# A change to a kernel

A Trainium2 kernel in raw Bass. Each change is traced through the code before it is run; then its result is given, and at the end why.

## The inputs

From the reference program:

~~~python
D_MODEL = 2048
BATCH = 1
SEQ = 256
DEPTH = 1
GRID_W = 64
D_MIX = D_MODEL
NH_A = 4
DH_A = D_MIX // 2 // NH_A
W_A = NH_A * DH_A
NH_B = 8
DH_B = (D_MIX - W_A) // NH_B
W_B = NH_B * DH_B
CHUNK = 64
WIN_ROWS_MAX = 8
WIN_COLS = 16
D_FF = ((8 * D_MODEL // 3 + 255) // 256) * 256
CONV_W = 3
N_MOD = 6
N_GATES = 4 * NH_A
IN_SIZES = (W_A, W_A, W_A, W_A, N_GATES, W_B, W_B, W_B)
IN_COLS = sum(IN_SIZES)
IN_SPLITS = tuple(int(s) for s in np.cumsum(IN_SIZES)[:-1])
EPS = 1e-6
HEAD_DIM = 64
A_Q_HEADS = 16
A_KV_HEADS = 4
A_GROUP = A_Q_HEADS // A_KV_HEADS
WINDOW = 128
B_HEADS = 16
BLOCK = 128
D_FF_2 = ((8 * D_MODEL // 3 + 255) // 256) * 256
A_Q_W = A_Q_HEADS * HEAD_DIM
A_KV_W = A_KV_HEADS * HEAD_DIM
B_W = B_HEADS * HEAD_DIM
IN_SPLITS_2 = (A_Q_W, A_KV_W, A_KV_W, B_W, B_W, B_W, D_MODEL, D_MODEL)
IN_WIDTH = sum(IN_SPLITS_2)
IN_OFFSETS = tuple(int(o) for o in np.cumsum(IN_SPLITS_2)[:-1])
_drawn_inputs = setup_inputs
def setup_inputs(seed=0):
    out = dict(first_inputs(seed))
    for name, value in second_inputs(seed + 1).items():
        if name != "x":
            out[name + "_2"] = value
    return out
def setup_inputs(seed=0):
    import zlib
    import numpy as np
    out = dict(_drawn_inputs(seed))
    spreads = {}
    factors = {'g_norm1': 7.778,
     'g_head_a': 8.0,
     'rpb': 8.0,
     'g_norm2': 7.418,
     'conv_b': 8.0,
     'norm_mix_g_2': 5.243,
     'sink_logits_2': 20.412,
     'norm_ffn_g_2': 4.088,
     'norm_final_g_2': 7.626}
    for name, (base, spread) in spreads.items():
        noise = np.random.default_rng([zlib.crc32(name.encode()), seed]).standard_normal(out[name].shape)
        drawn = base * np.exp(spread * noise) if base else spread * noise
        out[name] = __import__('jax').numpy.asarray(drawn.astype(out[name].dtype))
    for name, factor in factors.items():
        out[name] = (out[name] * factor).astype(out[name].dtype)
    return out
~~~

## The kernel

This version passes the check below. Parts that the changes do not touch are left out, as marked.

~~~python
from contextlib import ExitStack
import concourse.bass as bass
from concourse import mybir
F32 = mybir.dt.float32
F32R = mybir.dt.float32r
I32 = mybir.dt.int32
ALU = mybir.AluOpType
ACT = mybir.ActivationFunctionType
AX_X = mybir.AxisListType.X
P = 128
S = 256
ST = S // P
CW = 512
KB = 2
RING = 4
NEG = -1e30
EPS = 1e-6
# ... lines 18 to 23 left out
        self.kts = kts or w.shape[0] // P
        self.nb = self.kts // KB
        self.chunks, self.block0, self.chunk0 = chunks, block0, chunk0
        self.col0, self.col_e, self.col_i, self.rot = col0, col_e, col_i, rot
        assert (2 * self.nb) % RING == 0 and block0 % RING == 0
    def block(self, i, e, j):
        return self.block0 + e * self.nb + j + i * (2 * self.nb)
    def kt(self, j):
        return self.k0 + (j + self.rot) % self.nb * KB
    def slot(self, e, j):
        return (e * self.nb + j) % RING
# ... lines 35 to 40 left out
    def bank(self, e):
        return (self.chunk0 + e) % 2
    def col(self, i, e):
        return self.col0 + e * self.col_e + i * self.col_i
def walk(eng, chunks, step, cut=0, peel=False):
# ... lines 46 to 68 left out
def two_blocks(nc, x, c, w_ada, b_ada, g_norm1, w_in, b_gates, g_head_a, rpb, w_out, g_norm2, w_up,
               conv_w, conv_b, w_down, g_final, norm_mix_g_2, w_in_2, sink_logits_2, w_branch_a_2,
               w_branch_b_2, w_out_2, norm_ffn_g_2, w_ffn_in_2, w_ffn_down_2, norm_final_g_2, out):
    D = x.shape[2]
    DT = D // P
    F = w_down.shape[1]
# ... lines 75 to 77 left out
    WA = HA * DA
    HB = rpb.shape[1]
    RR, RC = rpb.shape[2], rpb.shape[3]
# ... lines 81 to 84 left out
    HS, HK, DH = 16, 4, 64
# ... lines 86 to 92 left out
    def gemm(w, chunks, col0=0, col_e=CW, col_i=2 * CW, rot=0, k0=0, kts=None):
        last = gemms[-1] if gemms else None
# ... lines 95 to 103 left out
    g_out = gemm(w_out, D // CW, rot=WA // P // KB)
    g_up = gemm(w_up, 2 * F // CW, col_e=F, col_i=CW)
    g_down = gemm(w_down, D // CW)
    N_QKV2 = HS * DH + 2 * HK * DH + 3 * HS * DH
# ... lines 108 to 113 left out
    g_down2 = gemm(w_ffn_down_2, D // CW)
    ctx = ExitStack()
    def sb(name, shape, dt=F32, scope=ctx):
        return scope.enter_context(nc.sbuf_tensor(name, shape, dt))
    def sem(name):
        return ctx.enter_context(nc.semaphore(name))
    with ctx:
        stat = sb("stat", [P, 16])
        rstd = sb("rstd", [P, 6, ST])
        rows2 = sb("rows2", [P, ST])
        ssq = sb("ssq", [P, ST, 4])
        c_act = sb("c_act", [P, DT])
        hcol = sb("hcol", [P, 3, 8])
        bg = sb("bg", [HA, 4])
        raw = sb("raw", [P, RING, KB, CW])
        w_hi = sb("w_hi", [P, RING, KB, CW], F32R)
        w_lo = sb("w_lo", [P, RING, KB, CW], F32R)
# ... lines 131 to 136 stand in the diff
        diag = sb("diag", [P, ST, P])
        vcol = sb("vcol", [P, 3, 104])
        junk = sb("junk", [P, CW])
        mod = sb("mod", [P, 4, DT])
# ... lines 141 to 150 left out
        ga1 = ada_sum[:, 0:2, :].rearrange("p a b -> p (a b)")
# ... lines 152 to 155 left out
        srow = sb("srow", [2 * DT, P], scope=s1)
# ... lines 157 to 179 left out
        xt1 = proj[:, :, QB0 + WA:QB0 + 2 * WA].rearrange("p t (b n) -> p b t n", b=2)
# ... lines 181 to 189 left out
        hf_ff = ff[:, 0].rearrange("p b (a s) -> p b a s", a=2)
        g4 = ff[:, 1].rearrange("p t (a s) -> p (t a) s", a=2)
        s2.close()
        s3 = ExitStack()
        proj2 = sb("proj2", [P, ST, N_QKV2], scope=s3)
        gates2 = sb("gates2", [P, ST, 2 * D], scope=s3)
# ... lines 196 to 201 stand in the diff
        s4.close()
        gp = [ctx.enter_context(nc.psum_tensor(f"gp{i}", [P, ST, CW], F32)) for i in range(2)]
        tp = ctx.enter_context(nc.psum_tensor("tp", [P, 4, CW], F32))
        raw_landed = [sem(f"raw_landed{i}") for i in range(RING)]
        hi_ready = sem("hi_ready")
        lo_ready = sem("lo_ready")
        block_used = sem("block_used")
        drained = [sem(f"drained{i}") for i in range(ST)]
        ada1_landed = [sem(f"ada1_landed{i}") for i in range(8)]
        ada_landed = [sem(f"ada_landed{i}") for i in range(AR)]
        ada_summed = sem("ada_summed")
# ... lines 213 to 220 left out
        mod_sum = sem("mod_sum")
        mod_rows = sem("mod_rows")
        mod_ready = sem("mod_ready")
# ... lines 224 to 237 left out
        x_final = sem("x_final")
        sq_ready = sem("sq_ready")
        ms_ready = sem("ms_ready")
        rms_ready = sem("rms_ready")
        rows_ready = sem("rows_ready")
# ... lines 243 to 248 stand in the diff
        dve_chain = sem("dve_chain")
        pool_chain = sem("pool_chain")
        gt_ready = sem("gt_ready")
        gl_ln = sem("gl_ln")
# ... lines 253 to 306 left out
        o2_hi = sem("o2_hi")
        o2_lo = sem("o2_lo")
        sk_z = sem("sk_z")
# ... lines 310 to 315 stand in the diff
        sk_a = sem("sk_a")
        sk_mask = sem("sk_mask")
        sig_ready = sem("sig_ready")
        merged = sem("merged")
        gained = sem("gained")
        final_rstd = sem("final_rstd")
        half_out = [sem(f"half_out{i}") for i in range(2 * ST)]
        out_landed = sem("out_landed")
# ... lines 324 to 328 left out
        PART3 = PART2 + 6 * DT
# ... lines 330 to 354 left out
        NP8 = DT // 2
        HB_NORM0, HB_ML, HB_NORM1, HB_NORM2 = 0, NP8, NP8 + 4, 2 * NP8 + 4
# ... lines 357 to 361 left out
        SK1 = SK0 + 9
# ... lines 363 to 377 left out
        SW = carve(7424, 64).rearrange("p (b a n) -> p b a n", b=2, a=4)
        LL = carve(4096, 768).rearrange("p (b n) -> p b n", b=2)
        SP_ = carve(4864, 768).rearrange("p (b n) -> p b n", b=2)
# ... lines 381 to 385 left out
        TRI = gate2[:, 256:384]
# ... lines 387 to 394 left out
        SW_N = S + P
        def chain(sem_, eng):
            count = [0]
            def link(ins):
                count[0] += 1
                ins.then_inc(sem_, 1)
                eng.wait_ge(sem_, count[0])
            return link
        block = ctx.enter_context(nc.Block())
        @block.sync
        def _(sp):
# ... lines 406 to 412 left out
            def prime(g):
                for j in range(RING):
                    load(g, 0, 0, j)
# ... lines 416 to 445 left out
            def stream(g, nxt=None):
                def step(i, e, first):
                    for j in range(g.nb):
                        if not (first and j < RING):
                            load(g, i, e, j)
                walk(sp, g.chunks, step)
                if nxt:
                    prime(nxt)
# ... lines 454 to 461 stand in the diff
        @block.gpsimd
        def _(pool):
            link = chain(pool_chain, pool)
# ... lines 465 to 472 left out
            nc.gpsimd.memset(ones[:, :], 1.0).then_inc(const_ready, 1)
# ... lines 474 to 604 left out
        def _(act):
            link = chain(act_chain, act)
            def split(g, i, e, j):
                b, s = g.block(i, e, j), g.slot(e, j)
                act.wait_ge(raw_landed[s], 16 * (g.turn(i, e, j) + 1))
                if not isinstance(b, int) or b >= RING:
                    act.wait_ge(block_used, b - (RING - 1))
                nc.scalar.copy(w_hi[:, s], raw[:, s]).then_inc(hi_ready, 1)
            def prime(g, js=range(RING)):
                for j in js:
                    split(g, 0, 0, j)
            def stream(g, drain, side=None, each=None, nxt=None, tail=None, unrolled=False, peel=False,
                       ahead=RING):
                def step(i, e, first):
                    for j in range(g.nb):
                        if not (first and j < ahead):
                            split(g, i, e, j)
                        if j == RING - 1 and not first:
                            drain(i if e else i - 1, 1 - e)
                        if each:
                            each(i, e, j, first)
                    if side and not first and e == 0:
                        side(i - 1)
                if unrolled:
                    walk_unrolled(act, g.chunks, step)
                else:
                    walk(act, g.chunks, step, peel=peel)
                if nxt:
                    prime(nxt, range(RING - 1 if tail else RING))
                if tail:
                    chunk_done(g, (g.chunks - 1) // 2, (g.chunks - 1) % 2)
                    tail()
                    prime(nxt, (RING - 1,))
                drain((g.chunks - 1) // 2, (g.chunks - 1) % 2)
            def chunk_done(g, i, e):
                act.wait_ge(block_used, g.done(i, e))
# ... lines 641 to 646 left out
            def square(n, c, x_ready):
                for t in range(ST):
                    x_ready(t)
                    if c == 0 and n and t == 0:
                        act.wait_ge(ms_ready, n)
                    k = 4 * ST * n + c * ST + t
                    if k:
                        act.wait_ge(sq_ready, k)
                    nc.scalar.activation(junk[:, :], xres[:, t, c * CW:(c + 1) * CW], ACT.Square,
                                         accum_out=ssq[:, t, c:c + 1]).then_inc(sq_ready, 1)
            def root(n):
                act.wait_ge(ms_ready, n + 1)
                nc.scalar.activation(stat[:, 4:6], stat[:, 2:4], ACT.Sqrt).then_inc(rms_ready, 1)
            def added(g, c, done0):
                return lambda t: act.wait_ge(x_final, done0 + ST * c + t + 1)
            def drained_to(g, c):
                return lambda t: act.wait_ge(drained[t], g.chunk0 + c + 1)
            def high_affine(kps):
                for kp in kps:
                    act.wait_ge(mod_ready, kp // 4 + 1)
                    act.wait_ge(xt_ready, HB_NORM0 + kp + 1)
                    if kp >= 2:
                        act.wait_ge(h_ready, HB_NORM0 + kp - 1)
                    for a in range(2):
                        kt = 2 * kp + a
                        last = nc.scalar.activation(hf[:, kp % 2, a], tp[:, kp % 4, a * S:(a + 1) * S],
                                                    ACT.Identity, bias=mod[:, 0, kt:kt + 1],
                                                    scale=mod[:, 1, kt:kt + 1])
# ... lines 675 to 686 stand in the diff
                    src = tp[:, kp % 4, :].rearrange("p (a s) -> p a s", a=2)
                    if scale is None:
                        last = nc.scalar.copy(dst[:, 2 * kp:2 * kp + 2, :], src)
                    else:
                        for a in range(2):
                            kt = 2 * kp + a
                            last = nc.scalar.activation(dst[:, kt, :], src[:, a], ACT.Identity,
                                                        scale=scale[:, kt:kt + 1])
                    last.then_inc(h_high, 1)
# ... lines 696 to 878 left out
            def out_each(i, e, j, first):
                if first and j in (4, 5):
                    high_direct(HB_ML, (0, 1) if j == 4 else (2, 3), h_hi, vcol[:, 0, VC["ghead"]:VC["ghead"] + 8])
                quarter1(i, e, j, first)
            act.preload_act_table(ACT.Sqrt)
# ... lines 884 to 890 stand in the diff
                    for t in range(ST):
                        act.wait_ge(drained[t], g_up.chunk(i, e))
                        nc.scalar.copy(ff[:, 0, t, :], gp[g_up.bank(e)][:, t, :]).then_inc(drained[t], 1)
# ... lines 894 to 944 left out
            def mixers(k):
# ... lines 946 to 950 left out
                if SW0 <= k < SK0:
                    h = k - SW0
                    if h < HS:
# ... lines 954 to 960 left out
                        nc.scalar.activation(SW[:, h % 2, 3, 0:2], SW[:, h % 2, 1, 0:2], ACT.Exp,
                                             bias=sink[:, h:h + 1]).then_inc(sw_exp, 1)
                    h = k - SW0 - 2
                    if 0 <= h < HS:
# ... lines 965 to 967 left out
                        nc.scalar.copy(PTS[h % 4], tp[:, 2, 0:SW_N]).then_inc(sw_ptc, 1)
                    h = k - SW0 - 4
                    if 0 <= h < HS and h % 2:
                        act.wait_ge(o2_mm, h + 1)
                        nc.scalar.copy(OA[:, h // 8, (h // 2) % 4], tp[:, 3, 0:S]).then_inc(o2_out, 1)
                if SK0 <= k < SK0 + 8:
                    n = k - SK0
                    act.wait_ge(q2_t, 6 + n + 1)
                    src = tp[:, n % 4, :].rearrange("p (a s) -> p a s", a=2)
                    if n < 4:
                        nc.scalar.copy(Q2[:, 2 * n:2 * n + 2], src).then_inc(q2_c, 1)
# ... lines 979 to 984 stand in the diff
                        if h >= 2:
                            act.wait_ge(sk_lb, h - 1)
                        link(nc.scalar.activation(LL[:, h % 2], tp[:, h % 2, 0:SW_N], ACT.Abs))
                        link(nc.scalar.activation(LL[:, h % 2], LL[:, h % 2], ACT.Exp, scale=-1.0))
                        nc.scalar.activation(LL[:, h % 2], LL[:, h % 2], ACT.Ln, bias=1.0).then_inc(sk_l, 1)
                    h = k - SK1 - 2
                    if 0 <= h < HS:
                        act.wait_ge(sk_arg, h + 1)
                        if h >= 4:
                            act.wait_ge(o2_mm, HS + h - 3)
# ... lines 995 to 1031 left out
            def drain_gate(i, e):
                if e == 0:
                    chunk_done(g_up2, i, e)
                    for t in range(ST):
                        act.wait_ge(drained[t], g_up2.chunk(i, e))
                        act.wait_ge(rows_ready, 2)
                        nc.scalar.activation(ff[:, 0, t, :], gp[g_up2.bank(e)][:, t, :], ACT.Silu,
                                             scale=rstd[:, 4, t:t + 1]).then_inc(drained[t], 1)
            def swiglu_side(i):
                act.wait_ge(ff_t, i + (g_up.chunks // 2 + 1))
                nc.scalar.copy(a_hi[:, bass.ds(i * 4, 4), :], tp[:, 0:2, :].rearrange(
                    "p a (b s) -> p (a b) s", b=2)).then_inc(ff_hi, 1)
            stream(g_up2, drain_gate, side=swiglu_side, each=root4, nxt=g_down2)
            def x_down2(c_):
                return drained_to(g_down2, c_)
            act.preload_act_table(ACT.Sqrt)
            quarter5 = quarter(5, g_down2, x_down2)
            def down2_each(i, e, j, first):
                if first and j == 4:
# ... lines 1051 to 1089 stand in the diff
            def transpose_x(n, kps, full0):
                pe.wait_ge(diag_ready, ST * (n + 1))
                for kp in kps:
                    if kp >= 4:
                        pe.wait_ge(h_full, full0 + kp - 3)
                    for a in range(2):
                        kt = 2 * kp + a
                        for t in range(ST):
# ... lines 1098 to 1107 stand in the diff
                    if kp >= 4:
                        pe.wait_ge(h_ready, base + kp - 3)
                    for a in range(2):
                        kt = 2 * kp + a
                        for t in range(ST):
                            if ready:
                                ready(t)
# ... lines 1115 to 1127 stand in the diff
            def sum_broadcast(src, bank):
                for q in range(4):
                    last = mm(bank(q), ones[:, :], src[:, q * CW:(q + 1) * CW],
                              start=True, stop=True)
# ... lines 1132 to 1295 left out
            def mixed_ready(j):
                if j < 4:
                    pe.wait_ge(na_lo, j + 1)
                else:
                    pe.wait_ge(h_ready, HB_ML + j - 3)
            def out_each(i, e, j, first):
                if first and j in (1, 2):
                    pe.wait_ge(ml_out, j)
                    transpose_in(HB_ML, (0, 1) if j == 1 else (2, 3), proj, 0)
                if first and j == 6:
                    pe.wait_ge(ada_summed, PART2C)
                    pe.wait_ge(h_ready, HB_ML + 4)
# ... lines 1308 to 1318 stand in the diff
                for b in range(2):
                    for f in range(4):
                        for t in range(ST):
                            o = (f % 2) * S + t * P
# ... lines 1323 to 1329 stand in the diff
                    if j == 3 and not first:
                        transpose_in(base, (2 * c_, 2 * c_ + 1), xres, 0, x_ready(c_))
                return each
# ... lines 1333 to 1337 left out
            def x_down(c_):
                return lambda t: pe.wait_ge(x_final, ST * (g_out.chunks + c_) + t + 1)
# ... lines 1340 to 1363 left out
            def mixers(k):
# ... lines 1365 to 1420 left out
                if SK1 <= k < SK_END:
                    h = k - SK1
                    if h < HS and h % 2 == 0:
# ... lines 1424 to 1430 left out
                        for u in range(2):
                            last = mm(tp[:, u, S:SW_N], K2[half(u), h // 2, P:S], Q2[half(u), h // 2, P:S],
                                      start=True, stop=True)
# ... lines 1434 to 1447 stand in the diff
                        outputs(HS, h // 2, (VS2 + (h - 1) * DH, VS2 + h * DH), (AAS[(h - 1) % 4], AAS[h % 4]))
            stream(g_in2b, h_hi, h_lo, 0, lambda j: None, each=at(g_in2b, mixers), unrolled=True)
            stream(g_bra, h_hi, h_lo, 0, lambda j: pe.wait_ge(o2_lo, j + 1))
# ... lines 1451 to 1456 left out
            stream(g_brb, h_hi, h_lo, WA // P, lambda j: pe.wait_ge(o2_lo, g_bra.nb + j + 1), each=merge_each)
# ... lines 1458 to 1465 left out
            def pair_up2(i):
                for t in range(ST):
                    pe.wait_ge(drained[t], g_up2.chunk(i, 1) + 1)
# ... lines 1469 to 1473 left out
                last.then_inc(ff_t, 1)
            stream(g_up2, h_hi, h_lo, 0, h_pairs(HB_NORM3), pair_up2, each=late(HB_NORM3, x_out2))
            def last_pair2(i, e, j, first):
# ... lines 1477 to 1483 stand in the diff
            V = nc.vector
            def split(g, i, e, j):
                s = g.slot(e, j)
                dve.wait_ge(hi_ready, g.block(i, e, j) + 1)
                V.tensor_tensor(w_lo[:, s], raw[:, s], w_hi[:, s].bitcast(F32), ALU.subtract
                                ).then_inc(lo_ready, 1)
            def prime(g, js=range(RING)):
# ... lines 1491 to 1497 stand in the diff
                            before(i, e, j, first)
                        if not (first and j < ahead):
                            split(g, i, e, j)
                        if j == RING - 1 and not first:
                            drain(i if e else i - 1, 1 - e)
                        if each:
                            each(i, e, j, first)
                        if early and (first or extra):
                            early(i, e, j, first)
                    if side and not first and e == 0:
                        side(i - 1)
                if unrolled:
                    walk_unrolled(dve, g.chunks, step)
# ... lines 1511 to 1517 stand in the diff
                drain((g.chunks - 1) // 2, (g.chunks - 1) % 2)
                if drain_first:
                    prime(nxt, (RING - 1,))
            def chunk_done(g, i, e):
                dve.wait_ge(block_used, g.done(i, e))
            def nothing(i, e):
                pass
            def drain_proj(g, dst, col0):
                def drain(i, e):
                    chunk_done(g, i, e)
# ... lines 1528 to 1538 stand in the diff
                for t in range(ST):
                    V.tensor_scalar(diag[:, t, :], ident[:, :], rstd[:, n, t:t + 1], None, ALU.mult
                                    ).then_inc(diag_ready, 1)
# ... lines 1542 to 1547 stand in the diff
                for kp in range(NP8):
                    dve.wait_ge(xt_ready, base + kp + 1)
                    if kp >= 2:
                        dve.wait_ge(h_ready, base + kp - 1)
                    for a in range(2):
                        kt = 2 * kp + a
                        last = V.tensor_scalar(buf[:, kp % 2, a], tp[:, kp % 4, a * S:(a + 1) * S],
                                               scale[:, kt:kt + 1], shift[:, kt:kt + 1], ALU.mult, ALU.add)
# ... lines 1556 to 1561 stand in the diff
            def low_direct(base, kps, hi, lo, scale=None):
                for kp in kps:
                    dve.wait_ge(h_high, base + kp + 1)
                    src = tp[:, kp % 4, :].rearrange("p (a s) -> p a s", a=2)
# ... lines 1566 to 1568 left out
                    else:
                        for a in range(2):
                            kt = 2 * kp + a
# ... lines 1572 to 1794 left out
            def drain_o(i, e):
                if e == 0:
                    copy_o(i, e)
                else:
                    gate_heads(1, lambda t: dve.wait_ge(drained[t], g_out.chunk0))
            stream(g_in_o, drain_o, each=in_o_each, before=at(g_in_o, neighbours_before), nxt=g_out,
# ... lines 1801 to 1814 stand in the diff
                            dve.wait_ge(drained[t], g.chunk0 + c_ + 1)
                            xs = xres[:, t, bass.ds(g.col(i, e), CW)]
                            V.tensor_tensor(xs, xs, buf[:, e, t, :], ALU.add).then_inc(x_final, 1)
                return drain
            def spread(dst, b0):
                for b in range(2):
                    V.tensor_copy(dst[:, b * 2 * CW:(b + 1) * 2 * CW],
                                  tp[:, 2 * b:2 * b + 2, :].rearrange("p t n -> p (t n)")).then_inc(mod_ready, 1)
                dve.wait_ge(mod_ready, b0 + 2)
            def out_each(i, e, j, first):
# ... lines 1825 to 1828 left out
                if 8 * c_ + j in OUT_ADA:
                    p = OUT_ADA.index(8 * c_ + j)
                    a = PART2C + p
                    dve.wait_ge(ada_landed[ada_slot(a)], ada_count(a))
                    dve.wait_ge(ada_summed, a - 3 if p >= 4 else PART2B)
                    add_ada(None, ada_ring[:, ada_slot(a), :], K1 + p // 4, acc[:, p % 4, :])
# ... lines 1835 to 1849 stand in the diff
                    chunk_done(g_up, i, e)
                    for t in range(ST):
                        dve.wait_ge(drained[t], g_up.chunk(i, e))
                        V.tensor_copy(ff[:, 1, t, :], gp[g_up.bank(e)][:, t, :]).then_inc(drained[t], 1)
# ... lines 1854 to 1959 left out
            def mixers_before(k):
# ... lines 1961 to 1976 left out
                if SK1 <= k < SK_END:
                    h = k - SK1 - 2
                    if 0 <= h < HS:
# ... lines 1980 to 1985 stand in the diff
                    if h < HS:
                        sw = SW[:, h % 2]
                        dve.wait_ge(sw_exp, h + 1)
# ... lines 1989 to 2033 left out
            def drain_add(g):
                def drain(i, e):
                    chunk_done(g, i, e)
                    for t in range(ST):
                        xs = xres[:, t, bass.ds(g.col(i, e), CW)]
                        V.tensor_tensor(xs, gp[g.bank(e)][:, t, :], xs, ALU.add).then_inc(drained[t], 1)
                return drain
# ... lines 2041 to 2053 left out
            def swiglu_side(i):
                dve.wait_ge(ff_hi, i + (g_up.chunks // 2 + 1))
                sl = bass.ds(i * 4, 4)
                V.tensor_tensor(a_lo[:, sl, :], tp[:, 0:2, :].rearrange("p b (a s) -> p (b a) s", a=2),
                                a_hi[:, sl, :].bitcast(F32), ALU.subtract).then_inc(ff_lo, 1)
            stream(g_up2, drain_up, side=swiglu_side, each=rows3, nxt=g_down2)
            def gain(c_):
                for t in range(ST):
                    dve.wait_ge(sq_ready, 4 * ST * 5 + ST * c_ + t + 1)
                    xs = xres[:, t, c_ * CW:(c_ + 1) * CW]
                    V.tensor_tensor(xs, xs, gate2[:, c_ * CW:(c_ + 1) * CW], ALU.mult).then_inc(gained, 1)
            def gain_each(i, e, j, first):
                if first and j == 4:
                    swiglu_side(g_up2.chunks // 2 - 1)
                if j == 9 and not first:
# ... lines 2069 to 2082 stand in the diff
        "norm_final_g_2"]
def kernel(**inputs):
    import numpy as _np
    import concourse.bacc as _bacc
# ... lines 2087 to 2100 left out
~~~

## The check

Each version is built for the chip and then run in the instruction-level simulator with its race detector on. The run must end, and the outputs must be finite and agree with the reference within bounds. A version can fail by a data race, a semaphore race, a deadlock, NaN or inf, wrong values, a read of memory that it has not written, or a refusal by the build. The simulator fills memory that was never written with NaN and refuses most reads of bytes that still belong to an earlier tile. The race detector takes semaphore waits and drains, with what follows from them, as order. Queue order serves between TensorE's matmuls and transposes, except in the row-tile case below; on another engine it does not order a compute instruction's write after an earlier compute instruction's read, whatever the distance. It also counts as data races, when nothing orders them, two engines on one PSUM bank and 32-partition quadrant, reads included; two matmuls from different row tiles of one tiling mode into one bank and quadrant; and two Pool instructions in which different Q7 cores both read or both write the same 16 partitions, the cores being counted from each operand's start partition. A wait on an engine's compute instruction covers its earlier compute instructions. Most reads of SBUF or PSUM bytes last written under another tensor's name are refused, padding included.

## Change 1, to the kernel above

~~~diff
--- before.py
+++ after.py
@@ -131,6 +131,10 @@
         xres = sb("xres", [P, ST, D])
         h_hi = sb("h_hi", [P, DT, S], F32R)
         h_lo = sb("h_lo", [P, DT, S], F32R)
+        sg = ExitStack()
+        sb("before_sp_hi", [P, 1152], scope=sg)
+        sp_hi = sb("sp_hi", [P, 2, 384], F32R, scope=sg)
+        sg.close()
         gate2 = sb("gate2", [P, D])
         ident = sb("ident", [P, P])
         ones = sb("ones", [P, P])
@@ -196,6 +200,12 @@
         tmp = sb("tmp", [P, 7488], scope=s3)
         sink = sb("sink", [P, HS], scope=s3)
         s3.close()
+        s5 = ExitStack()
+        sb("before_sp_lo", [P, ST * (N_QKV2 + 2 * D) + 4864], scope=s5)
+        sp_lo = sb("sp_lo", [P, 2, 384], F32R, scope=s5)
+        tri_r = sb("tri_r", [P, P], F32R, scope=s5)
+        one_r = sb("one_r", [P, P], F32R, scope=s5)
+        s5.close()
         s4 = ExitStack()
         m_hi = sb("m_hi", [P, DT, S], F32R, scope=s4)
         m_lo = sb("m_lo", [P, DT, S], F32R, scope=s4)
@@ -243,6 +253,7 @@
         diag_ready = sem("diag_ready")
         xt_ready = sem("xt_ready")
         h_full = sem("h_full")
+        first_rows = sem("first_rows")
         h_high = sem("h_high")
         h_ready = sem("h_ready")
         act_chain = sem("act_chain")
@@ -310,6 +321,9 @@
         sk_l = sem("sk_l")
         sk_sp = sem("sk_sp")
         sk_lb = sem("sk_lb")
+        sk_hi = sem("sk_hi")
+        sk_lo = sem("sk_lo")
+        sk_tri = sem("sk_tri")
         sk_suf = sem("sk_suf")
         sk_arg = sem("sk_arg")
         sk_exp = sem("sk_exp")
@@ -454,8 +468,8 @@
             for g, nxt in zip(gemms[1:], gemms[2:]):
                 stream(g, nxt)
             stream(g_down2)
-            for t, q in ((0, 0), (1, 0), (0, 1), (1, 1)):
-                sp.wait_ge(half_out[2 * t + q], 1)
+            for t, q in ((0, 0), (0, 1), (1, 1)):
+                sp.wait_ge(half_out[2 * t + q], 1 + q)
                 sp.dma_start(out[0, t * P:(t + 1) * P, q * (D // 2):(q + 1) * (D // 2)],
                              xres[:, t, q * (D // 2):(q + 1) * (D // 2)]).then_inc(out_landed, 16)
             sp.wait_ge(out_landed, 16 * 2 * ST)
@@ -675,12 +689,17 @@
                     last.then_inc(h_full, 1)
                     act.wait_ge(h_full, kp + 1)
                     nc.scalar.copy(h_hi[:, 2 * kp:2 * kp + 2, :], hf[:, kp % 2]).then_inc(h_high, 1)
-            def high(g, full0, src):
+            def high_norm1(g):
+                act.wait_ge(mod_ready, 5)
                 for kp in range(NP8):
                     if kp == HAND:
                         split(g, 0, 0, RING)
-                    act.wait_ge(h_full, full0 + kp + 1)
-                    nc.scalar.copy(h_hi[:, 2 * kp:2 * kp + 2, :], src[:, kp % 2]).then_inc(h_high, 1)
+                    act.wait_ge(xt_ready, HB_NORM1 + kp + 1)
+                    for a in range(2):
+                        kt = 2 * kp + a
+                        last = nc.scalar.activation(h_hi[:, kt, :], tp[:, kp % 4, a * S:(a + 1) * S], ACT.Identity,
+                                                    bias=mod[:, 2, kt:kt + 1], scale=mod[:, 3, kt:kt + 1])
+                    last.then_inc(h_high, 1)
             def high_direct(base, kps, dst, scale=None):
                 for kp in kps:
                     act.wait_ge(xt_ready, base + kp + 1)
@@ -884,7 +903,7 @@
             stream(g_out, nothing, each=out_each, nxt=g_up)
             square(1, 3, x_out(3))
             root(1)
-            high(g_up, NP8, hf_ff)
+            high_norm1(g_up)
             def drain_u(i, e):
                 if e == 0:
                     chunk_done(g_up, i, e)
@@ -979,6 +998,16 @@
                     else:
                         nc.scalar.mul(K2[:, 2 * (n - 4):2 * (n - 4) + 2], src, DH ** -0.5).then_inc(q2_c, 1)
                 if SK1 <= k < SK_END:
+                    h = k - SK1 - 1
+                    if h == -1:
+                        act.wait_ge(sk_mask, 1)
+                        nc.scalar.copy(tri_r[:, :], TRI)
+                        nc.scalar.copy(one_r[:, :], ones[:, :]).then_inc(sk_tri, 1)
+                    if 0 <= h < HS:
+                        act.wait_ge(sk_sp, h + 1)
+                        if h >= 2:
+                            act.wait_ge(sk_suf, h - 1)
+                        nc.scalar.copy(sp_hi[:, h % 2, :], SP_[:, h % 2]).then_inc(sk_hi, 1)
                     h = k - SK1
                     if h < HS:
                         act.wait_ge(sk_z, h // 2 + 1)
@@ -1051,39 +1080,66 @@
                     swiglu_side(g_up2.chunks // 2 - 1)
                 quarter5(i, e, j, first)
             stream(g_down2, nothing, each=down2_each)
-            square(5, 3, x_down2(3))
-            root(5)
+            def scaled(t, c0, c1, q):
+                xs = xres[:, t, c0:c1]
+                nc.scalar.activation(xs, xs, ACT.Identity, scale=rstd[:, 5, t:t + 1]).then_inc(half_out[q], 1)
+            def last_square(t):
+                act.wait_ge(drained[t], g_down2.chunk0 + g_down2.chunks)
+                act.wait_ge(sq_ready, 4 * ST * 5 + 3 * ST + t)
+                nc.scalar.activation(junk[:, :], xres[:, t, 3 * CW:D], ACT.Square,
+                                     accum_out=ssq[:, t, 3:4]).then_inc(sq_ready, 1)
+            def last_root(t):
+                act.wait_ge(ms_ready, 6 + t)
+                nc.scalar.activation(stat[:, 4 + t:5 + t], stat[:, 2 + t:3 + t], ACT.Sqrt).then_inc(rms_ready, 1)
+            last_square(0)
+            last_root(0)
             act.wait_ge(final_rstd, 1)
-            act.wait_ge(gained, ST * 4)
-            xs = xres[:, 1, 0:D // 2]
-            nc.scalar.activation(xs, xs, ACT.Identity, scale=rstd[:, 5, 1:2]).then_inc(half_out[2], 1)
+            act.wait_ge(gained, ST * 3)
+            scaled(0, 0, D // 2, 0)
+            last_square(1)
+            last_root(1)
+            act.wait_ge(final_rstd, 2)
+            scaled(1, 0, D // 2, 2)
+            act.wait_ge(half_out[2], 1)
+            act.dma_start(out[0, P:S, 0:D // 2], xres[:, 1, 0:D // 2]).then_inc(out_landed, 16)
         @block.tensor
         def _(pe):
             mm = nc.tensor.matmul
-            def stream(g, hi, lo, kt0, ready, side=None, each=None, unrolled=False):
+            def stream(g, hi, lo, kt0, ready, side=None, each=None, unrolled=False, rows_end=False):
+                def products(e, j, k, t):
+                    s, kt, n = g.slot(e, j), g.kt(j) + k, j * KB + k
+                    ps = slice(t * P, (t + 1) * P)
+                    o = gp[g.bank(e)][:, t, :]
+                    mm(o, hi[:, kt0 + kt, ps], w_hi[:, s, k, :], start=n == 0, stop=False)
+                    mm(o, hi[:, kt0 + kt, ps], w_lo[:, s, k, :], start=False, stop=False)
+                    return mm(o, lo[:, kt0 + kt, ps], w_hi[:, s, k, :], start=False, stop=n == g.kts - 1)
                 def step(i, e, first):
                     if not (first and g.chunk0 < 2):
                         for t in range(ST):
                             pe.wait_ge(drained[t], g.chunk(i, e) - 1)
-                    for j in range(g.nb):
+                    by_rows = rows_end and 2 * i + e == g.chunks - 1
+                    for j in range(g.nb - 2 if by_rows else g.nb):
                         pe.wait_ge(lo_ready, g.block(i, e, j) + 1)
                         if first:
                             ready(j)
-                        s = g.slot(e, j)
                         for k in range(KB):
-                            kt, n = g.kt(j) + k, j * KB + k
                             for t in range(ST):
-                                ps = slice(t * P, (t + 1) * P)
-                                o = gp[g.bank(e)][:, t, :]
-                                mm(o, hi[:, kt0 + kt, ps], w_hi[:, s, k, :], start=n == 0, stop=False)
-                                mm(o, hi[:, kt0 + kt, ps], w_lo[:, s, k, :], start=False, stop=False)
-                                last = mm(o, lo[:, kt0 + kt, ps], w_hi[:, s, k, :], start=False,
-                                          stop=n == g.kts - 1)
+                                last = products(e, j, k, t)
                         last.then_inc(block_used, 1)
                         if side and e == 0 and not first and j == 2:
                             side(i - 1)
                         if each:
                             each(i, e, j, first)
+                    if by_rows:
+                        pe.wait_ge(lo_ready, g.block(i, e, g.nb - 1) + 1)
+                        for t in range(ST):
+                            for j in (g.nb - 2, g.nb - 1):
+                                for k in range(KB):
+                                    last = products(e, j, k, t)
+                                if t == 1:
+                                    last.then_inc(block_used, 1)
+                            if t == 0:
+                                last.then_inc(first_rows, 1)
                 (walk_unrolled if unrolled else walk)(pe, g.chunks, step)
             def h_pairs(base):
                 return lambda j: pe.wait_ge(h_ready, base + j + 1)
@@ -1098,10 +1154,21 @@
                             last = mm(tp[:, kp % 4, a * S + t * P:a * S + (t + 1) * P],
                                       xres[:, t, kt * P:(kt + 1) * P], diag[:, t, :], start=True, stop=True)
                     last.then_inc(xt_ready, 1)
+            def transpose_raw(n, kps, full0):
+                pe.wait_ge(diag_ready, ST * (n + 1))
+                for kp in kps:
+                    if kp >= 4:
+                        pe.wait_ge(h_ready, full0 + kp - 3)
+                    for a in range(2):
+                        kt = 2 * kp + a
+                        for t in range(ST):
+                            last = mm(tp[:, kp % 4, a * S + t * P:a * S + (t + 1) * P],
+                                      xres[:, t, kt * P:(kt + 1) * P], diag[:, t, :], start=True, stop=True)
+                    last.then_inc(xt_ready, 1)
             def rest_of_x(n, full0):
                 def each(i, e, j, first):
-                    if first and j < 2:
-                        transpose_x(n, (4 + 2 * j, 5 + 2 * j), full0)
+                    if first and j < 3:
+                        transpose_raw(n, ((3, 4), (5, 6), (7,))[j], full0)
                 return each
             def transpose_in(base, kps, src, col0, ready=None):
                 for kp in kps:
@@ -1115,13 +1182,12 @@
                             last = nc.tensor.transpose(tp[:, kp % 4, a * S + t * P:a * S + (t + 1) * P],
                                                        src[:, t, col0 + kt * P:col0 + (kt + 1) * P], ident[:, :])
                     last.then_inc(xt_ready, 1)
-            def sum_rows(ready=None):
-                for q in range(2 * DT):
-                    if ready and q % 8 == 0:
-                        ready(q // 8)
+            def sum_rows(qs):
+                for q in qs:
                     last = mm(tp[0:2 * DT, 3, 0:P], pick[:, 2 * DT - 1 - q:4 * DT - 1 - q],
                               acc[:, q // 8, (q % 8) * P:(q % 8 + 1) * P], start=q == 0, stop=q == 2 * DT - 1)
-                last.then_inc(mod_sum, 1)
+                if q == 2 * DT - 1:
+                    last.then_inc(mod_sum, 1)
             def rows_to_columns(n):
                 pe.wait_ge(mod_rows, n)
                 nc.tensor.transpose(tp[:, 2, 0:2 * DT], srow[:, :], ident[0:2 * DT, 0:2 * DT]).then_inc(mod_sum, 1)
@@ -1308,11 +1374,14 @@
                     sum_broadcast(ga1, lambda q: tp[:, q, :]).then_inc(mod_sum, 1)
                 if i == 1 and e == 1 and j == 5:
                     pe.wait_ge(mod_ready, 4)
-                    sum_rows(lambda p: pe.wait_ge(ada_summed, PART3))
-            stream(g_out, h_hi, h_lo, 0, mixed_ready, each=out_each)
+                    pe.wait_ge(ada_summed, PART3)
+                    sum_rows(range(DT))
+            stream(g_out, h_hi, h_lo, 0, mixed_ready, each=out_each, rows_end=True, unrolled=True)
+            sum_rows(range(DT, 2 * DT))
             rows_to_columns(1)
+            transpose_raw(1, range(2), HB_NORM1)
             pe.wait_ge(mod_ready, 5)
-            transpose_x(1, range(4), NP8)
+            transpose_raw(1, (2,), HB_NORM1)
             def pair_up(i):
                 for t in range(ST):
                     pe.wait_ge(drained[t], g_up.chunk(i, 1) + 1)
@@ -1323,7 +1392,7 @@
                             last = nc.tensor.transpose(tp[:, 2 * b + f // 2, o:o + P],
                                                        ff[:, b, t, f * P:(f + 1) * P], ident[:, :])
                 last.then_inc(ff_t, 1)
-            stream(g_up, h_hi, h_lo, 0, h_pairs(HB_NORM1), pair_up, each=rest_of_x(1, NP8))
+            stream(g_up, h_hi, h_lo, 0, h_pairs(HB_NORM1), pair_up, each=rest_of_x(1, HB_NORM1))
             def early(base, x_ready):
                 def each(i, e, j, first):
                     c_ = 2 * i + e - 1
@@ -1434,14 +1503,16 @@
                         last.then_inc(sk_z, 1)
                     h = k - SK1 - 2
                     if 0 <= h < HS:
-                        pe.wait_ge(sk_sp, h + 1)
-                        pe.wait_ge(sk_mask, 1)
+                        pe.wait_ge(sk_lo, h + 1)
+                        pe.wait_ge(sk_tri, 1)
                         if h >= 1:
                             pe.wait_ge(sk_arg, h)
                         o = tp[:, 2]
-                        mm(o[:, 0:S], TRI, SP_[:, h % 2, 0:S], start=True, stop=False)
-                        mm(o[:, P:S], ones[:, :], SP_[:, h % 2, S:SW_N], start=False, stop=True)
-                        mm(o[:, S:SW_N], TRI, SP_[:, h % 2, S:SW_N], start=True, stop=True).then_inc(sk_suf, 1)
+                        for n, sp_ in enumerate((sp_hi, sp_lo)):
+                            mm(o[:, 0:SW_N], tri_r[:, :], sp_[:, h % 2, :], start=n == 0, stop=False)
+                        for n, sp_ in enumerate((sp_hi, sp_lo)):
+                            last = mm(o[:, P:S], one_r[:, :], sp_[:, h % 2, S:SW_N], start=False, stop=n == 1)
+                        last.then_inc(sk_suf, 1)
                     h = k - SK1 - 4
                     if 0 <= h < HS and h % 2:
                         pe.wait_ge(sk_a, h + 1)
@@ -1477,7 +1548,7 @@
                 if first and j == 1:
                     pair_up2(g_up2.chunks // 2 - 1)
             stream(g_down2, a_hi, a_lo, 0, lambda j: pe.wait_ge(ff_lo, g_up.chunks // 2 + j // 2 + 1),
-                   each=last_pair2)
+                   each=last_pair2, rows_end=True, unrolled=True)
         @block.vector
         def _(dve):
             link = chain(dve_chain, dve)
@@ -1491,7 +1562,7 @@
                 for j in js:
                     split(g, 0, 0, j)
             def stream(g, drain, side=None, each=None, before=None, nxt=None, tail=None, early=None,
-                       unrolled=False, peel=False, ahead=RING, drain_first=False):
+                       unrolled=False, peel=False, ahead=RING, drain_first=False, hold_last=False):
                 def step(i, e, first, extra=False):
                     for j in range(g.nb):
                         if before:
@@ -1511,7 +1582,7 @@
                 else:
                     walk(dve, g.chunks, step, CUT if early else 0, peel)
                 if nxt:
-                    prime(nxt, range(RING - 1 if tail or drain_first else RING))
+                    prime(nxt, range(RING - 1 if tail or drain_first or hold_last else RING))
                 if tail:
                     tail()
                     prime(nxt, (RING - 1,))
@@ -1528,11 +1599,13 @@
                     V.tensor_copy(dst[:, 1, bass.ds(col0 + i * 2 * CW + e * CW, CW)], gp[g.bank(e)][:, 1, :]
                                   ).then_inc(drained[1], 1)
                 return drain
-            def norm_stats(n):
+            def norm_stats(n, meanwhile=None):
                 dve.wait_ge(sq_ready, 4 * ST * (n + 1))
                 link(V.tensor_reduce(stat[:, 0:2], ssq[:, :, :], AX_X, ALU.add))
                 V.tensor_scalar(stat[:, 2:4], stat[:, 0:2], 1.0 / D, EPS, ALU.mult, ALU.add
                                 ).then_inc(ms_ready, 1)
+                if meanwhile:
+                    meanwhile()
                 dve.wait_ge(rms_ready, n + 1)
                 link(V.reciprocal(rstd[:, n, :], stat[:, 4:6]))
             def make_diag(n):
@@ -1542,6 +1615,7 @@
             def handover(g, full0, base, buf, scale, shift):
                 def low(kp):
                     dve.wait_ge(h_high, base + kp + 1)
+                    dve.wait_ge(h_full, full0 + kp + 1)
                     sl = slice(2 * kp, 2 * kp + 2)
                     V.tensor_tensor(h_lo[:, sl, :], buf[:, kp % 2], h_hi[:, sl, :].bitcast(F32), ALU.subtract
                                     ).then_inc(h_ready, 1)
@@ -1556,6 +1630,8 @@
                     last.then_inc(h_full, 1)
                     if kp:
                         low(kp - 1)
+                    if kp == 1:
+                        split(g, 0, 0, RING - 1)
                     if kp == HAND:
                         split(g, 0, 0, RING)
                 low(NP8 - 1)
@@ -1801,14 +1877,18 @@
                    drain_first=True, unrolled=True)
             def drain_gated(g, gate, buf, done0):
                 def drain(i, e):
-                    chunk_done(g, i, e)
                     c_ = 2 * i + e
-                    if c_ >= 2:
-                        dve.wait_ge(x_final, done0 + 2 * (c_ - 1))
                     own = g is g_out and c_ == g.chunks - 1
                     if own:
+                        dve.wait_ge(first_rows, 1)
                         dve.wait_ge(x_final, done0 + ST * c_)
+                    else:
+                        chunk_done(g, i, e)
+                        if c_ >= 2:
+                            dve.wait_ge(x_final, done0 + 2 * (c_ - 1))
                     for t in range(ST):
+                        if own and t:
+                            chunk_done(g, i, e)
                         V.tensor_tensor(buf[:, e, t, :], gp[g.bank(e)][:, t, :], gate[:, bass.ds(g.col(i, e), CW)],
                                         ALU.mult).then_inc(drained[t], 1)
                         if own:
@@ -1835,15 +1915,16 @@
                 if c_ == 1 and j == 1:
                     dve.wait_ge(mod_sum, 3)
                     spread(ga1, 2)
-                if c_ == 3 and j == 7:
-                    dve.wait_ge(mod_sum, 4)
-                    V.tensor_copy(srow[:, :], tp[0:2 * DT, 3, 0:P]).then_inc(mod_rows, 1)
-            stream(g_out, drain_gated(g_out, ga1, xt1, 0), each=out_each, nxt=g_up, drain_first=True)
+            drain_out = drain_gated(g_out, ga1, xt1, 0)
+            stream(g_out, drain_out, each=out_each, nxt=g_up, unrolled=True, hold_last=True)
+            def second_rows():
+                dve.wait_ge(mod_sum, 4)
+                V.tensor_copy(srow[:, :], tp[0:2 * DT, 3, 0:P]).then_inc(mod_rows, 1)
+            norm_stats(1, second_rows)
+            make_diag(1)
             dve.wait_ge(mod_sum, 5)
             mod_columns(1, "g2")
             V.memset(stat[:, 9:10], 0.0).then_inc(mod_ready, 1)
-            norm_stats(1)
-            make_diag(1)
             handover(g_up, NP8, HB_NORM1, hf_ff, mod[:, 3, :], mod[:, 2, :])
             def drain_g(i, e):
                 if e == 1:
@@ -1980,6 +2061,11 @@
                         dve.wait_ge(sk_suf, h + 1)
                         V.tensor_tensor(LB[:, h % 2], LB[:, h % 2], tp[:, 2, 0:SW_N], ALU.subtract
                                         ).then_inc(sk_arg, 1)
+                    h = k - SK1 - 1
+                    if 0 <= h < HS:
+                        dve.wait_ge(sk_hi, h + 1)
+                        V.tensor_tensor(sp_lo[:, h % 2, :], SP_[:, h % 2], sp_hi[:, h % 2, :].bitcast(F32),
+                                        ALU.subtract).then_inc(sk_lo, 1)
             def mixers_after(k):
                 if SW0 <= k < SK0:
                     h = k - SW0
@@ -2069,14 +2155,40 @@
                     if 2 * i + e == 1:
                         dve.wait_ge(gain_landed, 32)
                     gain(2 * i + e - 1)
-            stream(g_down2, drain_add(g_down2), each=gain_each, unrolled=True)
-            norm_stats(5)
-            V.memset(stat[:, 11:12], 0.0).then_inc(final_rstd, 1)
-            gain(3)
-            dve.wait_ge(gained, ST * 4)
-            for n in (0, 1, 3):
-                xs = xres[:, n // 2, (n % 2) * (D // 2):(n % 2 + 1) * (D // 2)]
-                V.tensor_scalar(xs, xs, rstd[:, 5, n // 2:n // 2 + 1], None, ALU.mult).then_inc(half_out[n], 1)
+            add_down2 = drain_add(g_down2)
+            def drain_last(t):
+                xs = xres[:, t, 3 * CW:D]
+                V.tensor_tensor(xs, gp[g_down2.bank(1)][:, t, :], xs, ALU.add).then_inc(drained[t], 1)
+            def last_mean(t):
+                dve.wait_ge(sq_ready, 4 * ST * 5 + 3 * ST + t + 1)
+                link(V.tensor_reduce(stat[:, t:t + 1], ssq[:, t, :], AX_X, ALU.add))
+                V.tensor_scalar(stat[:, 2 + t:3 + t], stat[:, t:t + 1], 1.0 / D, EPS, ALU.mult, ALU.add
+                                ).then_inc(ms_ready, 1)
+            def last_rstd(t):
+                dve.wait_ge(rms_ready, 6 + t)
+                V.reciprocal(rstd[:, 5, t:t + 1], stat[:, 4 + t:5 + t]).then_inc(final_rstd, 1)
+            def last_scaled(t):
+                dve.wait_ge(final_rstd, t + 1)
+                xs = xres[:, t, 3 * CW:D]
+                V.scalar_tensor_tensor(xs, xs, rstd[:, 5, t:t + 1], gate2[:, 3 * CW:D], ALU.mult, ALU.mult
+                                       ).then_inc(half_out[2 * t + 1], 1)
+                xs = xres[:, t, 2 * CW:3 * CW]
+                V.tensor_scalar(xs, xs, rstd[:, 5, t:t + 1], None, ALU.mult).then_inc(half_out[2 * t + 1], 1)
+            def drain_down2(i, e):
+                if 2 * i + e < g_down2.chunks - 1:
+                    return add_down2(i, e)
+                dve.wait_ge(first_rows, 2)
+                drain_last(0)
+                last_mean(0)
+                last_rstd(0)
+                chunk_done(g_down2, i, e)
+                drain_last(1)
+                dve.wait_ge(gained, ST * 3)
+                last_scaled(0)
+                last_mean(1)
+                last_rstd(1)
+                last_scaled(1)
+            stream(g_down2, drain_down2, each=gain_each, unrolled=True)
 _INS = ["x", "c", "w_ada", "b_ada", "g_norm1", "w_in", "b_gates", "g_head_a", "rpb", "w_out", "g_norm2",
         "w_up", "conv_w", "conv_b", "w_down", "g_final", "norm_mix_g_2", "w_in_2", "sink_logits_2",
         "w_branch_a_2", "w_branch_b_2", "w_out_2", "norm_ffn_g_2", "w_ffn_in_2", "w_ffn_down_2",
~~~

### Trace

1. Hunks in order.
- Aliases: `sp_hi` over `gate2`; `sp_lo`, `tri_r`, `one_r` over `tmp`.
- New semaphores `first_rows`, `sk_hi`, `sk_lo`, `sk_tri`.
- SP: three output DMAs, `half_out` waits become `1 + q`.
- ACT: `high_norm1` reads `tp` directly and writes `h_hi`; copies into `tri_r`, `one_r`, `sp_hi`; per-row final norm and one ACT-issued DMA.
- PE: `rows_end` ordering, `transpose_raw`, split `sum_rows`, reordered norm-1 transposes, float32r suffix matmuls into `tp[:, 2]`.
- DVE: `hold_last`, `meanwhile`, `handover` gains an `h_full` wait and a split, `drain_gated` uses `first_rows`, `second_rows`, the `sp_lo` subtract, `drain_down2`.

2. `tp` during norm 1. `tp` is `[P, 4, CW]` fp32, so `tp[:, n]` is 512 × 4 B = 2 KiB, one whole bank, on all 128 partitions. Who read it before? DVE `handover`: `dve.wait_ge(xt_ready, base + kp + 1)`, then `V.tensor_scalar(buf[:, kp % 2, a], tp[:, kp % 4, ...])`. The old ACT `high` read only SBUF (`src[:, kp % 2]`) after `h_full`. The bank had one reader.

3. After the change, ACT runs `act.wait_ge(xt_ready, HB_NORM1 + kp + 1)`, then `activation(h_hi[:, kt, :], tp[:, kp % 4, a * S:(a + 1) * S], ...)`. DVE `handover` is called with `base = HB_NORM1` and keeps its read. With DT = 16, NP8 = 8, HB_NORM1 = 12.
- kp = 0: both engines wait `xt_ready >= 13` and read bank `tp[:, 0]`.
- kp = 3: both wait for 16 and read `tp[:, 3]`.
- kp = 7: both wait for 20 and read `tp[:, 3]`.

4. Does anything order the two reads for kp = 0? ACT's waits are `mod_ready >= 5` and `xt_ready`. `mod_ready` reaches 5 from `V.memset(stat[:, 9:10], 0.0).then_inc(mod_ready, 1)`, which precedes `handover`, so it covers none of DVE's reads in `handover`. The old `act.wait_ge(h_full, full0 + kp + 1)` left with `high`. `xt_ready` 13 comes from PE's `transpose_raw(1, range(2), ...)`, issued before DVE's `handover` work. On the DVE side, the wait on `h_high` sits in `low(kp)`, which runs after DVE's own read of that bank: `low(0)` comes at kp = 1. `dve.wait_ge(h_ready, base + kp - 1)` for kp ≥ 2 is DVE's own count and reaches ACT only up to kp − 2. The lines between the read and `last.then_inc(h_full, 1)` are printed and hold no wait. Neither read precedes the other. The Trainium skill, "PSUM — Partial Sum Buffer", states that ScalarE and VectorE on one bank and quadrant collide, read against read included, and the check counts this as a data race. It arises at kp = 0 and at every later kp.

5. Is anything fatal met earlier, at the build? The new matmuls take float32r for both operands from SBUF and write PSUM: `o[:, 0:SW_N]` is 384 columns, within one bank. `start=True` comes only on the first matmul; the `P:S` matmuls accumulate on columns already written. ACT writing a float32r destination already appears as `activation(dst[:, kt, :], ...)` into `h_hi`; the Trainium skill does not say more about that conversion. `scalar_tensor_tensor` has its SBUF inputs and pointer scalar all starting at partition 0. `act.dma_start` is a plain fp32 copy on an HWDGE queue. Space: `sg` spans 1152 + 768 = 1920 ≤ 2048 elements of `gate2`; `s5` ends at 4864 + 768 + 256 = 5888 into the 7488 of `tmp`. No growth.

6. `rows_end` on `g_out`: kts = 16, nb = 8, last chunk 3. The j loop runs 0..5, so `each` still fires at `j == 5` with `sum_rows(range(DT))`. Blocks 6 and 7 each increment `block_used` at t = 1, keeping 8 per chunk. `first_rows` reaches 1 after row 0. `gp[..][:, 0]` and `[:, 1]` are separate banks, so DVE's read of row 0 under `first_rows >= 1` does not meet PE's writes of row 1; row 1 waits on `chunk_done`.

7. Deadlock from priming? DVE primes `g_up` blocks 0..2 before the final drain; these need ACT's splits, which wait `block_used >= b - 3`, met as PE finishes blocks 4..6 of the last chunk. PE needs only `lo_ready` of block 7, issued before the priming. Block 3 is split in `handover` at kp = 1 in place of the removed `drain_first` prime. Whether `handover` has other callers that would now split twice lies in omitted lines.

8. `mod_sum` chain: `sum_rows(range(16))` ends at q = 15 with no increment; the second call increments to 4. DVE `second_rows` waits for 4, copies `tp[0:32, 3]` to `srow`, PE transposes into `tp[:, 2]` (5). `transpose_raw` kp 0, 1 use banks 0, 1, free after `mod_ready >= 4`; kp 2 waits `mod_ready >= 5`. kp 3 writes bank 3 after `mod_rows`. For kp ≥ 4, `h_ready >= 12 + kp - 3` follows `low(kp - 4)`, which waits on both `h_high` and `h_full`, so PE's overwrite is ordered after both readers. The pairs (3,4), (5,6), (7) each precede the block that needs them. These close.

9. Stick-breaking aliases, later in the program. `sp_lo` starts at element 2·(N + 2D) + 4864 of the scope, the offset of `SP_ = carve(4864, 768)`, so the DVE subtract writes in place over `SP_` under a new name. The DVE write waits `sk_hi`, after ACT's read of `SP_`. PE's read of `sp_lo[h % 2]` must finish before DVE rewrites `SP_` two heads later; the writer's waits are omitted. `tri_r` and `one_r` cover `tmp` 5632..5888; which carve owns that range is omitted. `nc.scalar.copy(one_r, ones).then_inc(sk_tri, 1)` covers the earlier `tri_r` copy. Each new name is written before PE reads it.

10. Final norm. `ms_ready >= 6 + t` and `rms_ready >= 6 + t` agree with the old `root(5)` waiting for 6. `sq_ready`: 40 + 6 + t before, 47 + t after. `half_out[1]` and `[3]` get two increments, matching `1 + q`. Four DMAs give 64 = `16 * 2 * ST`. `last_rstd(0)` needs ACT's `last_root(0)`, which needs only `last_mean(0)`; ACT's `gained >= 6` is met inside the stream. No cycle.

11. Weighing. The build checks of step 5 close. The unordered ACT and DVE reads of `tp[:, 0]` in step 4 exist on every schedule, in the first block, ahead of the open alias questions of step 9. The run should stop there with a PSUM bank conflict reported as a data race.

Verdict before the run: it fails with a data race (chance of passing: 5 in 100).

### Result

The version failed with a data race.

~~~text
PsumBankConflict: PSUM bank conflict (core 0): Activation READ(tp) and the earlier DVE READ(tp) both use PSUM bank 4, partitions 0-31, and nothing orders them: the earlier instruction is DVE instruction #484 and engine Activation is only synchronized with DVE instructions through #482.
Prior Instruction I-15134 : DVE TensorScalarPtr out=[dt.float32@ff_set+256:[[2048, 128], [1, 256]]] in=[dt.float32@tp_set+256:[[2048, 128], [1, 256]], dt.float32@mod_set+49:[[64, 128], [1, 1]], dt.float32@mod_set+33:[[64, 128], [1, 1]]] op0=AluOpType.mult reverse0=False op1=AluOpType.add reverse1=False apply_transpose=False is_tensor_scalar_addr=False is_scalar_tensor_tensor=False is_tensor_tensor_scan=False negate_second_output=False  update:S[h_full]++1
Current Instruction I-3174 : ACT Activation wait:S[xt_ready]>=13 out=[dt.float32r@h_hi_set:[[4096, 128], [1, 256]]] in=[dt.float32@tp_set:[[2048, 128], [1, 256]], dt.float32@mod_set+32:[[64, 128], [1, 1]], dt.float32@mod_set+48:[[64, 128], [1, 1]], 0] func=ActivationFunctionType.Identity 
~~~

## Trying a fix

Step 4 of the trace found this fault. The message's Activation I-3174 waits only for `xt_ready` 13 and reads `tp` for kp = 0; DVE I-15134, instruction #484, is the a = 1 read in `handover`, while Activation is synchronized only through #482, before both of that block's reads.

~~~diff
--- before.py
+++ after.py
@@ -696,4 +696,5 @@
                         split(g, 0, 0, RING)
                     act.wait_ge(xt_ready, HB_NORM1 + kp + 1)
+                    act.wait_ge(h_full, NP8 + kp + 1)
                     for a in range(2):
                         kt = 2 * kp + a
~~~

`handover` raises `h_full` to 8 + kp + 1 after its second read of the bank, so ACT's read follows in every block; PE rewrites it only after `low` has waited for `h_high`. No cycle appears: DVE signals block kp before `low(kp - 1)`, and the split at `HAND` precedes ACT's new wait. The main risk is a second fault hidden so far, likeliest in the `sp_hi` and `sp_lo` aliases, whose neighbouring uses are left out. Chance of passing: 72 in 100.

The patched version passed the check.

The run confirms that waiting for `h_full >= NP8 + kp + 1` clears the reported conflict and that the change then passes whole; the patched version was not run on a chip. It cures the fault. ACT still reads `tp` directly and gives up only reading a block's bank beside DVE. The first cause's "waits only for `xt_ready` 13" is too narrow: `act.wait_ge(mod_ready, 5)` comes first, though it covers neither read. The feared alias fault did not appear.

## Why change 1 failed

The rule is in the message and in the Trainium skill, "PSUM — Partial Sum Buffer", which agree: two engines may not use one bank and quadrant at once, reads and disjoint columns included. Before the change, `high` waited on `h_full` and copied from the SBUF buffer `hf_ff`, so ACT never touched `tp` here.

A chip could be harmed (not run): that page reports `PSUM_COLLISION` and mostly wrong read data when such reads overlap.

The trace in hindsight. Step 4 decided it: both reads hang on `xt_ready >= 13` and `mod_ready` precedes `handover`. The failing run stopped at kp = 0, so its "every later kp" was not shown by a run.

Step 7 is false in "PE needs only `lo_ready` of block 7": before block 6 PE also waits `mod_ready >= 4` and `ada_summed >= PART3` at `j == 5`.

Step 9's placing of `sp_lo` on `SP_` assumed that the omitted `carve` indexes `tmp`. The patched version keeps the aliases and the `kp == 1` split and passed, so the doubts of steps 7 and 9 are closed for the simulator.

To carry over. When a change moves an engine's input from an SBUF copy to the PSUM source, list the other engines that read or write that bank in the same 32-partition quadrants and find what orders each access against the new read. Two engines waiting on the same producer count are not ordered by that wait, and disjoint columns of one bank and quadrant do not make them safe.
